# A change to a kernel

A Trainium2 kernel in raw Bass. Each change is traced through the code before it is run; then its result is given, and at the end why.

## The inputs

From the reference program:

~~~python
D_MODEL = 1024
BATCH = 1
SEQ = 512
DEPTH = 1
CHUNK = 64
POOL_WIDTH = D_MODEL // 2
POOL_GROUPS = 4
POOL_GROUP_DIM = POOL_WIDTH // POOL_GROUPS
POOL_WINDOWS = (2, 4, 8, 16)
CONV_WIDTH = D_MODEL // 2
CONV_K = 31
D_FF = 4 * D_MODEL
IN_COLS = POOL_WIDTH + 2 * CONV_WIDTH + 2 * D_MODEL
EPS = 1e-6
DEPTH_2 = 2
N_A_LAYERS = DEPTH_2 // 2
N_B_LAYERS = DEPTH_2 - N_A_LAYERS
A_HEADS = 8
A_DK = 128
A_DV = 128
A_CONV = 4
A_CHUNK = 64
A_QK = A_HEADS * A_DK
A_V = A_HEADS * A_DV
A_IN = 2 * A_QK + 2 * A_V + 2 * A_HEADS
B_HEADS = 16
B_KV_HEADS = 4
B_GROUP = B_HEADS // B_KV_HEADS
B_DH = 64
B_WINDOW = 128
B_BLOCK = 128
FFN_DIM = 2816
FFN_CONV = 3
_drawn_inputs = setup_inputs
def setup_inputs(seed=0):
    out = dict(first_inputs(seed))
    for name, value in second_inputs(seed + 1).items():
        if name != "x":
            out[name + "_2"] = value
    return out
def setup_inputs(seed=0):
    import zlib
    import numpy as np
    out = dict(_drawn_inputs(seed))
    spreads = {}
    factors = {'conv_ln_b': 5.376,
     'a_onorm_2': 3.128,
     'kv_norm_2': 4.917,
     'kv_b_2': 5.575,
     'b_norm_2': 8.0,
     'b_b_q_2': 8.0,
     'b_b_o_2': 14.699,
     'f_conv_b_2': 4.492,
     'b_sinks_2': 8.0}
    for name, (base, spread) in spreads.items():
        noise = np.random.default_rng([zlib.crc32(name.encode()), seed]).standard_normal(out[name].shape)
        drawn = base * np.exp(spread * noise) if base else spread * noise
        out[name] = __import__('jax').numpy.asarray(drawn.astype(out[name].dtype))
    for name, factor in factors.items():
        out[name] = (out[name] * factor).astype(out[name].dtype)
    return out
~~~

## The kernel

This version passes the check below. Parts that the changes do not touch are left out, as marked.

~~~python
from contextlib import ExitStack
import numpy as np
import concourse.bass as bass
from concourse import mybir
from concourse.alu_op_type import AluOpType as ALU
ACT = mybir.ActivationFunctionType
F32 = mybir.dt.float32
F32R = mybir.dt.float32r
P = 128
T = 512
NCH = T // P
D = 1024
KT = D // P
EPS = 1e-6
# ... lines 15 to 17 left out
HEADS = 8
SLOTS = 4
# ... lines 20 to 26 left out
U_WO = U_BRANCH + 8
U_MLP = U_WO + 8
U_DELTA = U_MLP + 64
U_AOUT = U_DELTA + 32
U_FFN0 = U_AOUT + 8
MID_GROUPS = (8, 8, 6)
U_KV = U_FFN0 + sum(2 * g + 8 for g in MID_GROUPS)
U_Q = U_KV + 4
# ... lines 35 to 49 left out
C_ID = 0
# ... lines 51 to 59 left out
def build(nc, io):
    with ExitStack() as ctx:
        def sb(name, cols, dt=F32):
# ... lines 63 to 80 stand in the diff
            tag, _, kind = name.rpartition("_")
            if tag in NORMS and kind in KINDS:
                return "norm_" + kind, NORMS[tag][KINDS[kind]]
# ... lines 84 to 86 left out
        def S(name):
            name = shared(name)[0]
            if name not in sems:
                sems[name] = ctx.enter_context(nc.semaphore(name))
            return sems[name]
        X = sb("X", KT * T)
        pairA = (sb("A_hi", KT * T, F32R), sb("A_lo", KT * T, F32R))
        pairB = (sb("B_hi", KT * T, F32R), sb("B_lo", KT * T, F32R))
# ... lines 95 to 102 left out
        mhalf = sb("mhalf", 2 * NCH)
        R = sb("R", T)
        SQ = sb("SQ", 2 * T)
        SS = sb("SS", T)
        tok = sb("tok", 64)
# ... lines 108 to 110 left out
        rowp, tailw = small[:, 0:48], small[:, 48:48 + KT * 16]
        pw = (sb("pw_hi", 512, F32R), sb("pw_lo", 512, F32R))
        ps = [ctx.enter_context(nc.psum_tensor(f"ps{b}", [P, 512], F32)) for b in range(8)]
        def par_col(name, k=0):
            c = _cols[name][0] + k
            return par[:, c:c + 1] if isinstance(c, int) else par[:, bass.ds(c, 1)]
        def tile(buf, m, n=1):
            return buf[:, m * T:(m + n) * T] if isinstance(m, int) else buf[:, bass.ds(m * T, n * T)]
        ident = cst[:, C_ID:C_ID + P]
# ... lines 120 to 122 left out
        def carve(n):
            nonlocal o
            o += n
            assert o <= NSCR, (o, NSCR)
            return scr[:, o - n:o]
# ... lines 128 to 152 left out
        def count(name, n):
            return n + CREDIT.get(name, 0) + shared(name)[1]
# ... lines 155 to 157 left out
        def rnd(base, i):
            assert base % SLOTS == 0
            return base // SLOTS + i
        def split_hi(act, r, s):
# ... lines 162 to 165 left out
        def split_lo(dve, r, s):
# ... lines 167 to 170 left out
        def ahead(eng, split, r, k):
            split(eng, r + (k + LEAD) // SLOTS, (k + LEAD) % SLOTS)
# ... lines 173 to 176 left out
        def blocks(pe, bank, s, pair, first, n, at=0, wait=None):
            for k in range(n):
# ... lines 179 to 181 left out
                hi, lo = tile(pair[0], first + k), tile(pair[1], first + k)
# ... lines 183 to 186 left out
        def part_blocks(pe, bank, s, pair, first, end, total=KT, wait=None):
            for k in range(first, end):
# ... lines 189 to 191 left out
                hi, lo = tile(pair[0], k), tile(pair[1], k)
# ... lines 193 to 196 left out
        def two_units(pe, r, pair, wait, late, n=KT):
            for s in range(2):
                unit_wait(pe, r, s)
                part_blocks(pe, s, s, pair, 0, n - late, n, wait)
            for s in range(2):
                part_blocks(pe, s, s, pair, n - late, n, n, wait).then_inc(S(f"unit_done{s}"), 1)
        def open_bank(s, spare):
            return s if s < 2 else spare + s - 2
        def open_segment(pe, r, s, pair, first, end, wait, spare):
            if first == 0:
                pe.wait_ge(S(f"w_hi{s}"), count(f"w_hi{s}", r + 1))
                pe.wait_ge(S(f"w_lo{s}"), count(f"w_lo{s}", r + 1))
                if s < 2:
                    pe.wait_ge(S(f"evac{s + 2}"), count(f"evac{s + 2}", r))
            last = part_blocks(pe, open_bank(s, spare), s, pair, first, end, KT, wait)
            if end == KT:
                last.then_inc(S(f"unit_done{s}"), 1)
        def open_row(pe, tag):
            pe.wait_ge(S(tag + "_rt"), count(tag + "_rt", 1))
            spread(pe, tok[:, NCH:2 * NCH], 3).then_inc(S(tag + "_row"), 1)
        def open_loaded(pe, r, pair, tag, spare):
            wait = pair_wait(tag)(pe)
            for q in range(4):
                for s in range(q):
                    open_segment(pe, r, s, pair, 2 * q, 2 * q + 2, wait, spare)
                if q < 3:
                    open_segment(pe, r, q, pair, 0, 2 * q + 2, wait, spare)
            token_sums(pe, tag, KT, 2)
            open_segment(pe, r, 3, pair, 0, KT - 2, wait, spare)
            pe.wait_ge(S("cst_in"), count("cst_in", 16))
            open_row(pe, tag)
# ... lines 228 to 255 stand in the diff
            pe.wait_ge(S(f"evac{s}"), count(f"evac{s}", r))
            blocks(pe, s % 2, s, pair, 0, KT).then_inc(S(f"unit_done{s}"), 1)
        def unit(pe, r, s, pair, n=KT, wait=None):
            unit_wait(pe, r, s)
            blocks(pe, s % 2, s, pair, 0, n, wait=wait).then_inc(S(f"unit_done{s}"), 1)
        def evac_wait(eng, r, s):
            eng.wait_ge(S(f"unit_done{s}"), count(f"unit_done{s}", r + 1))
        def norm_act(act, tag, g, pair, xready, splits=False):
# ... lines 264 to 270 left out
        def square(act, tag, m, src, scale=1.0):
            if m > 1:
                act.wait_ge(S(tag + "_ss"), count(tag + "_ss", max(1, m - 2)))
            nc.scalar.activation(tile(SQ, m % 2), src, ACT.Square, scale=scale).then_inc(S(tag + "_sq"), 1)
        def norm_lo(dve, tag, g, pair, m):
            dve.wait_ge(S(tag + "_hi"), count(tag + "_hi", m + 1))
            nc.vector.scalar_tensor_tensor(out=tile(pair[1], m), in0=tile(X, m), scalar=par_col(g, m),
                                           in1=tile(pair[0], m).bitcast(F32), op0=ALU.mult, op1=ALU.subtract)\
                .then_inc(S(tag + "_lo"), 1)
# ... lines 280 to 297 left out
        def token_sums(pe, tag, n, bank):
            sums_early(pe, tag, n, bank)
            sums_last(pe, tag, n, bank)
# ... lines 301 to 304 left out
        def token_rsqrt(pool, tag):
            pool.wait_ge(S(tag + "_ms"), count(tag + "_ms", 1))
            nc.gpsimd.tensor_tensor(tok[:, NCH:2 * NCH], tok[:, 0:NCH], mhalf[:, 0:NCH], ALU.pow)\
                .then_inc(S(tag + "_rt"), 1)
# ... lines 309 to 317 left out
        def norm_row(act, tag, bank=2):
            act.wait_ge(S(tag + "_row"), count(tag + "_row", 1))
            nc.scalar.activation(R[:], ps[bank + 1][:], ACT.Copy).then_inc(S(tag + "_R"), 1)
        def pair_wait(tag):
            def wait(pe):
# ... lines 323 to 337 left out
        AC = [carve(T) for _ in range(2)]
# ... lines 339 to 343 left out
        DT, EG, QD = carve(T), carve(T), carve(T)
# ... lines 345 to 351 left out
        HC = HEADS * NCH
        BA = carve(NCH * 16)
        BAv = BA.rearrange("p (c n) -> p n c", c=NCH)
        BETA, G, NGC, EGC, EGL, EKD, Z1, Z2 = (carve(HC) for _ in range(8))
        NEA = carve(HEADS)
        TK = carve(32)
        SUMK, SUMQ, SUMO = carve(NCH), carve(NCH), carve(NCH)
        GROW = carve(P)
        SQO = carve(T)
        gc_rows = nc.dram_tensor("gc_rows", (HEADS, T), F32, kind="Internal").ap()
# ... lines 362 to 376 left out
        def chunk(ap, c):
            return ap[:, c * P:(c + 1) * P]
# ... lines 379 to 504 left out
        def conv_c0(act, h, k):
            act.wait_ge(S(f"evac{k}"), count(f"evac{k}", rnd(U_DELTA, h) + 1))
            nc.scalar.activation(AC[k % 2], AU[k % 2][:, APAD:APAD + T], ACT.Copy,
                                 scale=half[:, bass.ds(8 + (k * 8 + h) * 4 + 3, 1)]).then_inc(S("d_c0"), 1)
        def conv_tanh(act, h, k):
            at = head_count(h)
            if k < 3:
                act.wait_ge(S("d_tap"), at("d_tap", 3 * (k + 1)))
            else:
                act.wait_ge(S(f"evac{k}"), count(f"evac{k}", rnd(U_DELTA, h) + 1))
            nc.scalar.activation(AT[k % 2], AC[k % 2], ACT.Tanh).then_inc(S("d_th"), 1)
        def conv_act(act, h, k):
            if k < 3:
                conv_c0(act, h, k)
            conv_tanh(act, h, k)
# ... lines 520 to 574 left out
        def conv_dve(dve, h, k, step, bank=None):
            at = head_count(h)
            v = nc.vector
            if step == 0:
                evacuate(dve, rnd(U_DELTA, h), k, AU[k % 2][:, APAD:APAD + T], 1.0, R[:], bank=bank)
            elif step < 4:
                tap = 3 - step
                if step == 1:
                    dve.wait_ge(S("d_c0"), at("d_c0", k + 1))
                else:
                    dve.wait_ge(S("d_tap"), at("d_tap", 3 * k + step - 1))
                v.scalar_tensor_tensor(out=AC[k % 2], in0=AU[k % 2][:, tap:tap + T],
                                       scalar=half[:, bass.ds(8 + (k * 8 + h) * 4 + tap, 1)],
                                       in1=AC[k % 2], op0=ALU.mult, op1=ALU.add).then_inc(S("d_tap"), 1)
            else:
                dve.wait_ge(S("d_th"), at("d_th", k + 1))
                out = [KQv[:, :, 1, :], KQv[:, :, 0, :], v3(VT)][k]
                v.scalar_tensor_tensor(out=out, in0=v3(AT[k % 2]), scalar=1.0, in1=v3(AC[k % 2]),
                                       op0=ALU.add, op1=ALU.mult).then_inc(S("d_qkv"), 1)
# ... lines 594 to 724 left out
        def evacuate(dve, r, k, out, scalar, in1, op1=ALU.mult, op0=ALU.mult, bank=None):
            evac_wait(dve, r, k)
            return nc.vector.scalar_tensor_tensor(out=out, in0=ps[k % 2 if bank is None else bank][:], scalar=scalar, in1=in1,
                                                  op0=op0, op1=op1).then_inc(S(f"evac{k}"), 1)
        def residual_pe(pe, base, pair, wait, n=KT, late=2, begun=False):
# ... lines 730 to 737 left out
        def residual_act(act, base, tag, g, pair, end=False):
# ... lines 739 to 748 left out
        def residual_dve(dve, base, tag, g, pair, bias=None, end=False):
# ... lines 750 to 763 left out
        def ffn_bases(base):
            first = 0
            for n in MID_GROUPS:
                yield base, base + 2 * n, first, n
                base, first = base + 2 * n + 8, first + n
        def hidden_rounds(eng, base, first, n, one_round, opened=1):
# ... lines 770 to 775 left out
        def ffn_pe(pe, L, base, inpair, mid, ntag, end=False):
# ... lines 777 to 791 left out
        def ffn_act(act, L, base, mid, ntag, next_tag, next_g, next_pair, end=False):
            t = f"f{L}"
            for up, down, first, n in ffn_bases(base):
                def one_round(i, begin):
# ... lines 796 to 806 stand in the diff
                        if not begin or k > 1:
                            act.wait_ge(S(t + "_prod"), count(t + "_prod", q))
                        if side == 0:
                            w3, b = half[:, bass.ds(104 + q * 3 + 2, 1)], half[:, bass.ds(170 + q, 1)]
                        else:
                            w3, b = par_col(f"f_conv{L}", (22 + q) * 3 + 2), par_col(f"f_bias{L}", 22 + q)
                        nc.scalar.activation(FC[side], FU[side][:, FPAD:FPAD + T], ACT.Identity, scale=w3, bias=b)\
                            .then_inc(S(t + "_c0"), 1)
                        if side == 0:
                            act.wait_ge(S(t + "_tap"), count(t + "_tap", 4 * q + 2))
                            nc.scalar.activation(FT, FC[0], ACT.Tanh).then_inc(S(t + "_th"), 1)
# ... lines 818 to 828 left out
        def ffn_dve(dve, L, base, mid, ntag, next_tag, next_g, next_pair, end=False):
# ... lines 830 to 835 left out
            for u in FU:
                v.memset(u[:, 0:FPAD], 0.0).then_inc(S(t + "_pad"), 1)
# ... lines 838 to 843 stand in the diff
                        r = rnd(up, i)
                        if begin and k == 0:
                            dve.wait_ge(S(ntag + "_R"), count(ntag + "_R", 1))
                            dve.wait_ge(S(t + "_pad"), count(t + "_pad", 2))
# ... lines 848 to 854 stand in the diff
                            v.scalar_tensor_tensor(out=FC[0], in0=FT, scalar=1.0, in1=FC[0], op0=ALU.add,
                                                   op1=ALU.mult).then_inc(S(t + "_gate"), 1)
# ... lines 857 to 880 left out
        def ffn_pool(pool, L, base, mid):
            t = f"f{L}"
            for up, down, first, n in ffn_bases(base):
                with pool.Fori(0, n // 2) as i:
                    for j in range(2):
                        pool.wait_ge(S(t + "_hi"), count(t + "_hi", first + 2 * i + j + 1))
                        nc.gpsimd.tensor_tensor(tile(mid[1], 2 * i + j), PR[j],
                                                    tile(mid[0], 2 * i + j).bitcast(F32), ALU.subtract)\
# ... lines 889 to 895 stand in the diff
        SC = [carve(2 * T) for _ in range(2)]
        PT = [carve(2 * T) for _ in range(2)]
        MX = carve(64)
        DD = carve(T)
# ... lines 900 to 903 left out
        def scores_pe(pe, j):
# ... lines 905 to 908 left out
            for b in range(NCH):
                lo = max(b - 1, 0) * P
# ... lines 911 to 925 left out
        def values_pe(pe, j):
# ... lines 927 to 929 left out
            for b in range(NCH):
                if b % 2 == 0:
                    pe.wait_ge(S("s_pt"), count("s_pt", 2 * j + b // 2 + 1))
                for half_ in range(0 if b else 1, 2):
                    key = (b - 1 + half_) * P + 64 * e
                    col = b * 256 + half_ * P
                    last = pe.matmul(ps[6 + t % 2][64 * e:64 * e + 64, b * P:(b + 1) * P], VA_T[t % 2][:, key:key + 64],
                                     PT[e][:, col:col + P], start=half_ == 0 or b == 0, stop=half_ == 1)
            if e:
# ... lines 939 to 953 stand in the diff
            def part(m, first, end):
                s = m % SLOTS
                if m < KT:
                    if first == 0:
                        unit_wait(pe, rnd(U_Q, m // SLOTS), s)
                    last = part_blocks(pe, m % 2, s, pairB, first, end)
                    if end == KT:
                        last.then_inc(S(f"unit_done{s}"), 1)
                elif first == 0:
# ... lines 963 to 969 stand in the diff
                if j < 2 * KT - 1:
# ... lines 971 to 977 left out
            residual_pe(pe, U_BO, pairA, wait_o, late=2, begun=True)
        def attention_act(act):
# ... lines 980 to 995 stand in the diff
                den = MX[:, 8 * e:8 * e + 8]
                neg = MX[:, 16 + 4 * e:20 + 4 * e]
                a.activation(MX[:, 24 + 4 * e:28 + 4 * e], neg, ACT.Exp, bias=rowp[:, 16 + j:17 + j])\
# ... lines 999 to 1004 left out
            for j in range(2 * KT):
# ... lines 1006 to 1008 left out
                for n in range(2):
                    act.wait_ge(S("s_tr"), count("s_tr", 2 * j + n + 1))
                    lo = 0 if n else P
# ... lines 1012 to 1015 left out
                if e:
                    act.wait_ge(S("s_o"), count("s_o", t + 1))
                    a.activation(tile(pairA[0], t), ps[6 + t % 2][:], ACT.Copy).then_inc(S("t_hi"), 1)
            residual_act(act, U_BO, "n_f1", "f_norm1", pairB)
        def attention_dve(dve):
# ... lines 1021 to 1045 stand in the diff
                if t:
                    dve.wait_ge(S("q_t"), count("q_t", t))
                evacuate(dve, r, k, AW, 1.0, R[:])
                dve.wait_ge(S(f"evac{k}"), count(f"evac{k}", r + 1))
                v.tensor_scalar(QT[t % 2], AW, par_col("b_q", t), 0.125, ALU.add, ALU.mult).then_inc(S("q_t"), 1)
            def maxima(j):
                e = j % 2
                for n in range(2):
                    dve.wait_ge(S("s_p"), count("s_p", 2 * j + n + 1))
                    lo = 0 if n else P
# ... lines 1056 to 1060 left out
                v.tensor_reduce(mx, sc3(e), mybir.AxisListType.X, ALU.max).then_inc(S("s_mx"), 1)
# ... lines 1062 to 1099 left out
        def second_block_pe(pe):
            wait_na = pair_wait("na")(pe)
            for k in range(KT):
                for s in range(2):
                    open_segment(pe, rnd(U_DELTA, 0), s, pairA, k, k + 1, wait_na, 4)
                if k == 0:
                    pe.wait_ge(S("pw_lo"), count("pw_lo", 2))
                hi, lo = tile(pairA[0], k), tile(pairA[1], k)
                c = slice(k * 16, (k + 1) * 16)
                pe.matmul(ps[6][0:16, :], TW[0][:, c], hi, start=k == 0, stop=False)
# ... lines 1110 to 1123 stand in the diff
            pe.matmul(ps[6][:, 128:128 + HC], ones[:], G, start=True, stop=True).then_inc(S("g_sum"), 1)
            for c in range(NCH):
                pe.matmul(chunk(ps[2], c), G[:, c:c + 1].broadcast_to([P, P]), tri, start=True, stop=True)
            pe.matmul(ps[7][0:HC, 0:P], G, tri, start=True, stop=True).then_inc(S("g_sum"), 1)
            for s in range(2, SLOTS):
                pe.wait_ge(S(f"evac{s}"), count(f"evac{s}", rnd(U_DELTA, 0) + 1))
            token_major_kq(pe, head_count(0))
            pe.wait_ge(S("g_done"), count("g_done", 4))
            pe.wait_ge(S("ekd_sub"), count("ekd_sub", 1))
# ... lines 1133 to 1135 left out
            residual_pe(pe, U_AOUT, pairB, o_wait(pe), late=1, begun=True)
# ... lines 1137 to 1140 left out
        def second_block_act(act):
            a = nc.scalar
            act.wait_ge(S("row_in"), 32)
            a.activation(TW[0], tailw, ACT.Copy).then_inc(S("pw_hi"), 1)
# ... lines 1145 to 1178 stand in the diff
            delta_act(act, HEADS - 1, False)
            residual_act(act, U_AOUT, "nf0", "f_norm0", pairA)
            ffn_act(act, 0, U_FFN0, pairB, "nf0", "kv", "kv_norm", pairA)
            attention_act(act)
            ffn_act(act, 1, U_FFN1, pairA, "n_f1", "fin", None, None, end=True)
        def second_block_dve(dve):
            v = nc.vector
            for u in AU:
                v.memset(u[:, 0:APAD], 0.0).then_inc(S("zeros"), 1)
# ... lines 1188 to 1232 stand in the diff
            delta_dve(dve, HEADS - 1, False)
            residual_dve(dve, U_AOUT, "nf0", "f_norm0", pairA)
            ffn_dve(dve, 0, U_FFN0, pairB, "nf0", "kv", "kv_norm", pairA)
            attention_dve(dve)
            ffn_dve(dve, 1, U_FFN1, pairA, "n_f1", "fin", None, None, end=True)
# ... lines 1238 to 1259 left out
        def _(sp):
            sp.dma_start(par[:], io["par"]).then_inc(S("par_in"), 16)
            for q in range(SLOTS):
                sp.dma_start(tile(X, 2 * q, 2), io["xT"][:, 2 * q * T:2 * (q + 1) * T]).then_inc(S(f"x_in{q}"), 16)
# ... lines 1264 to 1279 left out
        def _(pe):
# ... lines 1281 to 1299 left out
            for g in range(4):
                pe.wait_ge(S("pooled_lo"), count("pooled_lo", g + 1))
                c = slice(g * P, (g + 1) * P)
                hi, lo = tile(pairB[0], g), tile(pairB[1], g)
# ... lines 1304 to 1327 left out
            for k in range(4):
                pair_wait("ln")(pe)(k)
                for s in range(2):
                    for half_ in range(2):
                        c = slice(s * 1024 + (4 * half_ + k) * P, s * 1024 + (4 * half_ + k + 1) * P)
                        hi, lo = tile(pairB[0], k), tile(pairB[1], k)
# ... lines 1334 to 1350 left out
                    open_by_tile(pe, rnd(U_MLP, 0), pairA, "n1", 6)
# ... lines 1352 to 1368 left out
        def _(act):
# ... lines 1370 to 1406 left out
            for g in range(4):
                act.wait_ge(S("mix_done"), count("mix_done", g + 1))
                nc.scalar.activation(tile(pairB[0], 4 + g), ps[4 + g][:], ACT.Copy,
                                     scale=par_col("pool_scale", g)).then_inc(S("mixed_hi"), 1)
# ... lines 1411 to 1416 left out
            for j in range(4):
# ... lines 1418 to 1420 left out
                nc.scalar.activation(TG[:, (j % 2) * T:(j % 2 + 1) * T], tile(CV, j), ACT.Identity,
                                     scale=half[:, j:j + 1], bias=half[:, 4 + j:5 + j]).then_inc(S("ln_y"), 1)
# ... lines 1423 to 1426 left out
                nc.scalar.activation(tile(pairB[0], j), tile(CV, j), ACT.Copy).then_inc(S("ln_hi"), 1)
# ... lines 1428 to 1433 left out
            act.dma_start(X[:], io["xT"]).then_inc(S("x_back"), 16)
            act.wait_ge(S("br_lo"), count("br_lo", 8))
            for i in range(2):
                for k in range(SLOTS):
                    m = 4 * i + k
                    ahead(act, split_hi, rnd(U_WO, i), k)
                    evac_wait(act, rnd(U_WO, i), k)
                    nc.scalar.activation(tile(Y, m), ps[k % 2][:], ACT.Copy, scale=0.5).then_inc(S(f"evac{k}"), 1)
                    act.wait_ge(S(f"evac{k}"), count(f"evac{k}", rnd(U_WO, i) + 1))
                    square(act, "post0", m, tile(Y, m))
# ... lines 1444 to 1457 stand in the diff
                        act.wait_ge(S("mlp_sq"), count("mlp_sq", n - 1))
                        bank = open_bank(k, 6) if opened else k % 2
# ... lines 1460 to 1464 left out
                for i in range(2):
                    for k in range(SLOTS):
                        ahead(act, split_hi, rnd(U_MLP, g * 4 + 2 + i), k)
                        if last:
                            act.wait_ge(S(f"evac{k}"), count(f"evac{k}", rnd(U_MLP, g * 4 + 2 + i) + 1))
                            square(act, "post1", 4 * i + k, tile(Y, 4 * i + k))
# ... lines 1471 to 1476 left out
        def _(dve):
# ... lines 1478 to 1482 left out
            v.memset(mhalf[:, NCH:2 * NCH], 0.5).then_inc(S("const"), 1)
            v.memset(VP, 0.0).then_inc(S("zeros"), 1)
# ... lines 1485 to 1613 left out
            def add_normed(tag, xtag, g, bank, next_tag, next_g):
                dve.wait_ge(S(tag + "_row"), count(tag + "_row", 1))
                for m in range(KT):
# ... lines 1617 to 1622 left out
                    v.tensor_tensor(tile(X, m), tile(X, m), t, ALU.add).then_inc(S(xtag), 1)
                    if m:
                        norm_lo(dve, next_tag, next_g, pairA, m - 1)
                norm_lo(dve, next_tag, next_g, pairA, KT - 1)
            ahead(dve, split_lo, rnd(U_MLP, 0), 0)
            token_mean(dve, "post0", 4, D)
            ahead(dve, split_lo, rnd(U_MLP, 0), 1)
# ... lines 1630 to 1639 stand in the diff
                        t = TG[:, (k % 2) * T:(k % 2 + 1) * T]
                        if not (first and 4 * i + k < 2):
# ... lines 1642 to 1654 left out
            with dve.Fori(1, 3) as g:
                mlp_group(g, False)
# ... lines 1657 to 1672 stand in the diff
            second_block_dve(dve)
        @block.gpsimd
        def _(pool):
            g_ = nc.gpsimd
# ... lines 1677 to 1682 left out
            step = 0
            for g, window in enumerate(POOL_WINDOWS):
                u = UP[g % 2]
                pool.wait_ge(S(f"evac{g}"), count(f"evac{g}", rnd(U_POOL, 0) + 1))
                pool.wait_ge(S("zeros"), count("zeros", 3))
                src, shift = u, 1
                while shift < window:
                    dst = PAB[step % 2]
                    lo = 2 * shift - 1
                    if step:
                        pool.wait_ge(S("pool_step"), count("pool_step", step))
# ... lines 1694 to 1697 left out
                pool.wait_ge(S("pool_step"), count("pool_step", step))
# ... lines 1699 to 1702 left out
                pool.wait_ge(S("pool_step"), count("pool_step", step))
                inv = cst[:, C_INV + 16 * g:C_INV + 16 * (g + 1)]
                g_.tensor_tensor(dst[:, 16:32], src[:, 16:32], inv, ALU.mult).then_inc(S("pool_step"), 1)
                step += 1
                pool.wait_ge(S("pool_step"), count("pool_step", step))
                g_.tensor_tensor(PO[g], dst[:, 16:UPW], u[:, 16:UPW], ALU.subtract).then_inc(S("pooled"), 1)
                pool.wait_ge(S("pooled"), count("pooled", g + 1))
            def conv_sum(i):
                for t in range(1, ACC_TAPS):
# ... lines 1712 to 1717 left out
                    g_.tensor_tensor(CVB, CTMP[:, 0:T] if t == 1 else CVB, tmp, ALU.add).then_inc(S("conv_acc"), 1)
# ... lines 1719 to 1735 left out
            token_rsqrt(pool, "post0")
            sum_squares(pool, "n1", KT)
            token_rsqrt(pool, "n1")
            with pool.Fori(0, 4) as g:
# ... lines 1740 to 1749 stand in the diff
    return b.transpose(1, 0, 2).reshape(P, n * P)
def _pack(inp):
    f = np.float32
    ws = np.zeros((U_END, P, 1024), f)
# ... lines 1754 to 1784 left out
        first = 0
# ... lines 1786 to 1840 left out
    row = np.concatenate([inp["a_A_log_2"][0], inp["a_dt_bias_2"][0], inp["b_sinks_2"][0][heads], -slopes[heads]])
# ... lines 1842 to 1859 left out
~~~

## The check

Each version is built for the chip and then run in the instruction-level simulator with its race detector on. The run must end, and the outputs must be finite and agree with the reference within bounds. A version can fail by a data race, a semaphore race, a deadlock, NaN or inf, wrong values, a read of memory that it has not written, or a refusal by the build. The simulator fills memory that was never written with NaN and refuses most reads of bytes that still belong to an earlier tile.

## Change 1, to the kernel above

~~~diff
--- before.py
+++ after.py
@@ -63,18 +63,19 @@
             return ctx.enter_context(nc.sbuf_tensor(name, [P, cols], dt))
         sems = {}
         NORMS = {}
-        so_far = {"one": 0, "sq": 0, "ss": 0, "hi": 0}
+        so_far = {"one": 0, "sq": 0, "ss": 0, "hi": 0, "row": 0}
         for tag, squared, split in (("n0", 8, 8), ("ln", 4, 4), ("post0", 8, 0), ("n1", 8, 8), ("post1", 8, 0),
                                     ("na", 8, 8), ("nf0", 8, 8), ("kv", 8, 8), ("bn", 0, 8), ("n_f1", 8, 8),
                                     ("fin", 8, 0)):
             NORMS[tag] = dict(so_far)
             NORMS[tag]["R"] = so_far.get("R", 0)
             so_far["one"] += squared > 0
+            so_far["row"] += squared > 0 and tag != "n1"
             so_far["sq"] += squared
             so_far["ss"] += max(squared - 2, 0)
             so_far["hi"] += split
-            so_far["R"] = NORMS[tag]["R"] + (tag in ("n0", "n1", "na", "nf0", "kv", "n_f1"))
-        KINDS = {"hi": "hi", "lo": "hi", "sq": "sq", "ss": "ss", "sum": "one", "ms": "one", "rt": "one", "row": "one",
+            so_far["R"] = NORMS[tag]["R"] + (tag in ("n0", "na", "nf0", "kv", "n_f1"))
+        KINDS = {"hi": "hi", "lo": "hi", "sq": "sq", "ss": "ss", "sum": "one", "ms": "one", "rt": "one", "row": "row",
                  "R": "R"}
         FFN_STEPS = dict(half=2, pad=2, c0=44, tap=88, th=22, gate=22, prod=22, hi=22, lo=22)
         def shared(name):
@@ -228,28 +229,23 @@
             open_segment(pe, r, 3, pair, KT - 2, KT, wait, spare)
         def open_by_tile(pe, r, pair, tag, spare):
             wait = pair_wait(tag)(pe)
-            for k in range(KT - 2):
-                for s in range(SLOTS):
+            for k in range(KT):
+                for s in range(3):
                     open_segment(pe, r, s, pair, k, k + 1, wait, spare)
-            for s in range(2):
-                open_segment(pe, r, s, pair, KT - 2, KT, wait, spare)
-                if s == 0:
-                    token_sums(pe, tag, KT, 2)
-            open_segment(pe, r, 2, pair, KT - 2, KT, wait, spare)
-            open_row(pe, tag)
-            open_segment(pe, r, 3, pair, KT - 2, KT, wait, spare)
+            token_sums(pe, tag, KT, 2)
+            open_segment(pe, r, 3, pair, 0, KT, wait, spare)
         def open_late(pe, r, pair, tag, spare, late=2):
             wait = pair_wait(tag)(pe)
-            for s in range(SLOTS):
-                if s == 2:
+            for s in range(3):
+                open_segment(pe, r, s, pair, 0, KT - late, wait, spare)
+                if s == 1:
                     sums_early(pe, tag, KT, 2)
-                elif s == 3:
+                elif s == 2:
                     sums_last(pe, tag, KT, 2)
-                open_segment(pe, r, s, pair, 0, KT - late, wait, spare)
-            for s in range(SLOTS):
+            for s in range(3):
                 open_segment(pe, r, s, pair, KT - late, KT, wait, spare)
-                if s == 0:
-                    open_row(pe, tag)
+            open_row(pe, tag)
+            open_segment(pe, r, 3, pair, 0, KT, wait, spare)
         def unit_after_opening(pe, r, s, pair):
             pe.wait_ge(S(f"w_hi{s}"), count(f"w_hi{s}", r + 1))
             pe.wait_ge(S(f"w_lo{s}"), count(f"w_lo{s}", r + 1))
@@ -796,11 +792,11 @@
                     for k in range(SLOTS):
                         r = rnd(up, i)
                         if begin and k == 0:
-                            for ahead_k in range(2):
+                            for ahead_k in range(SLOTS):
                                 ahead(act, split_hi, r, ahead_k)
                             norm_row(act, ntag)
                             act.wait_ge(S(t + "_half"), count(t + "_half", 2))
-                        if not begin or k > 1:
+                        if not begin:
                             ahead(act, split_hi, r, k)
                         q, side = first + 2 * i + k // 2, k % 2
                         act.wait_ge(S(f"evac{k}"), count(f"evac{k}", r + 1))
@@ -838,6 +834,8 @@
             for k in range(2):
                 ahead(dve, split_lo, rnd(base, 0), k)
             token_mean(dve, ntag, 2, D)
+            for k in range(2, SLOTS):
+                ahead(dve, split_lo, rnd(base, 0), k)
             for up, down, first, n in ffn_bases(base):
                 def one_round(i, begin):
                     for k in range(SLOTS):
@@ -848,7 +846,7 @@
                         q, side = first + 2 * i + k // 2, k % 2
                         evacuate(dve, r, k, FU[side][:, FPAD:FPAD + T], 1.0, R[:],
                                  bank=open_bank(k, 4) if begin else k % 2)
-                        if not begin or k > 1:
+                        if not begin:
                             ahead(dve, split_lo, r, k)
                         if side:
                             dve.wait_ge(S(t + "_th"), count(t + "_th", q + 1))
@@ -889,7 +887,7 @@
                                                         .then_inc(S(t + "_lo"), 1)
         o = 0
         KA = [carve(T) for _ in range(2)]
-        VF = carve(T)
+        VFS = [carve(T) for _ in range(2)]
         VA_T = [carve(T) for _ in range(2)]
         QT = [carve(T) for _ in range(2)]
         AW = carve(T)
@@ -939,15 +937,12 @@
                 last.then_inc(S("s_o"), 1)
         def attention_pe(pe):
             open_late(pe, rnd(U_KV, 0), pairA, "kv", 6)
-            for m in range(2):
+            pe.wait_ge(S("bn_lo"), count("bn_lo", 8))
+            def values_by_token(m):
                 pe.wait_ge(S("v_f"), count("v_f", m + 1))
-                if m:
-                    pe.wait_ge(S("v_t"), count("v_t", m))
                 for c in range(NCH):
-                    last = pe.transpose(chunk(ps[4], c), chunk(VF, c), ident)
+                    last = pe.transpose(chunk(ps[4 + m], c), chunk(VFS[m], c), ident)
                 last.then_inc(S("v_tr"), 1)
-            pe.wait_ge(S("v_t"), count("v_t", 2))
-            pe.wait_ge(S("bn_lo"), count("bn_lo", 8))
             def wait_o(k):
                 pe.wait_ge(S("t_hi"), count("t_hi", k + 1))
                 pe.wait_ge(S("t_lo"), count("t_lo", k + 1))
@@ -963,7 +958,10 @@
                     unit_wait(pe, rnd(U_BO, 0), s)
                     part_blocks(pe, s, s, pairA, 0, KT - 2, wait=wait_o)
             unit_after_opening(pe, rnd(U_Q, 0), 0, pairB)
+            values_by_token(0)
+            values_by_token(1)
             part(1, 0, KT // 2)
+            pe.wait_ge(S("v_t"), count("v_t", 2))
             scores_pe(pe, 0)
             for j in range(2 * KT):
                 t, e = j // 2, j % 2
@@ -980,16 +978,15 @@
             a = nc.scalar
             for k in range(2):
                 ahead(act, split_hi, rnd(U_KV, 0), k)
+            for m in range(KT):
+                a.activation(tile(pairB[0], m), tile(X, m), ACT.Copy, scale=par_col("b_norm", m))\
+                    .then_inc(S("bn_hi"), 1)
+            for k in range(2, SLOTS):
+                ahead(act, split_hi, rnd(U_KV, 0), k)
             norm_row(act, "kv")
-            for k in range(SLOTS):
-                if k > 1:
-                    ahead(act, split_hi, rnd(U_KV, 0), k)
-                for m in (2 * k, 2 * k + 1):
-                    a.activation(tile(pairB[0], m), tile(X, m), ACT.Copy, scale=par_col("b_norm", m))\
-                        .then_inc(S("bn_hi"), 1)
             for m in range(2):
                 act.wait_ge(S("v_tr"), count("v_tr", m + 1))
-                a.activation(VA_T[m], ps[4][:], ACT.Copy).then_inc(S("v_t"), 1)
+                a.activation(VA_T[m], ps[4 + m][:], ACT.Copy).then_inc(S("v_t"), 1)
             def exps(j):
                 e = j % 2
                 act.wait_ge(S("s_mx"), count("s_mx", 2 * j + 2))
@@ -1021,25 +1018,24 @@
             v = nc.vector
             for k in range(2):
                 ahead(dve, split_lo, rnd(U_KV, 0), k)
+            for m in range(4):
+                norm_lo(dve, "bn", "b_norm", pairB, m)
             token_mean(dve, "kv", 2, D)
+            for m in range(4, KT):
+                norm_lo(dve, "bn", "b_norm", pairB, m)
+            for k in range(2, SLOTS):
+                ahead(dve, split_lo, rnd(U_KV, 0), k)
             for e in range(2):
                 v.memset(SC[e][:, 0:P], -FAR).then_inc(S("zeros"), 1)
                 v.tensor_copy(DD[:, e * 256:(e + 1) * 256], cst[:, C_DIST:C_DIST + 256]).then_inc(S("zeros"), 1)
             dve.wait_ge(S("zeros"), count("zeros", 9))
-            for k in range(SLOTS):
+            dve.wait_ge(S("kv_R"), count("kv_R", 1))
+            for k in (2, 3, 0, 1):
                 r = rnd(U_KV, 0)
-                if k > 1:
-                    ahead(dve, split_lo, r, k)
-                if k == 0:
-                    dve.wait_ge(S("kv_R"), count("kv_R", 1))
                 evacuate(dve, r, k, AW, 1.0, R[:], bank=open_bank(k, 6))
                 dve.wait_ge(S(f"evac{k}"), count(f"evac{k}", r + 1))
-                if k > 2:
-                    dve.wait_ge(S("v_tr"), count("v_tr", k - 2))
-                v.tensor_scalar(KA[k] if k < 2 else VF, AW, par_col("kv_b", k), None, ALU.add)\
+                v.tensor_scalar(KA[k] if k < 2 else VFS[k - 2], AW, par_col("kv_b", k), None, ALU.add)\
                     .then_inc(S("k_f" if k < 2 else "v_f"), 1)
-                for m in (2 * k, 2 * k + 1):
-                    norm_lo(dve, "bn", "b_norm", pairB, m)
                 dve.wait_ge(S("k_f" if k < 2 else "v_f"), count("k_f" if k < 2 else "v_f", k % 2 + 1))
             def q_tile(t):
                 r, k = rnd(U_Q, t // SLOTS), t % SLOTS
@@ -1110,14 +1106,15 @@
                 pe.matmul(ps[6][0:16, :], TW[0][:, c], lo, start=False, stop=False)
                 last = pe.matmul(ps[6][0:16, :], TW[1][:, c], hi, start=False, stop=k == KT - 1)
             last.then_inc(S("tail"), 1)
-            open_segment(pe, rnd(U_DELTA, 0), 2, pairA, 0, 2, wait_na, 4)
             token_sums(pe, "na", KT, 2)
-            open_segment(pe, rnd(U_DELTA, 0), 2, pairA, 2, KT, wait_na, 4)
-            open_row(pe, "na")
+            open_segment(pe, rnd(U_DELTA, 0), 2, pairA, 0, 3, wait_na, 4)
             pe.wait_ge(S("tail_copy"), count("tail_copy", 1))
             for c in range(NCH):
                 last = pe.transpose(ps[6][:, c * 16:(c + 1) * 16], DT[0:16, c * P:(c + 1) * P], ident[0:16, 0:16])
             last.then_inc(S("tail_tok"), 1)
+            open_segment(pe, rnd(U_DELTA, 0), 2, pairA, 3, 6, wait_na, 4)
+            open_row(pe, "na")
+            open_segment(pe, rnd(U_DELTA, 0), 2, pairA, 6, KT, wait_na, 4)
             open_segment(pe, rnd(U_DELTA, 0), 3, pairA, 0, KT, wait_na, 4)
             pe.wait_ge(S("g_tok"), count("g_tok", 1))
             pe.matmul(ps[6][:, 64:64 + HC], tri, G, start=True, stop=True)
@@ -1145,34 +1142,32 @@
             for k in range(2):
                 ahead(act, split_hi, rnd(U_DELTA, 0), k)
             norm_act(act, "na", "a_norm", pairA, lambda e, m: e.wait_ge(S("x2"), count("x2", m + 1)))
+            for k in range(2, SLOTS):
+                ahead(act, split_hi, rnd(U_DELTA, 0), k)
+            a.activation(NEA, rowp[:, 0:8], ACT.Exp).then_inc(S("g_act"), 1)
             norm_row(act, "na")
-            for k in range(SLOTS):
-                if k > 1:
-                    ahead(act, split_hi, rnd(U_DELTA, 0), k)
-                conv_act(act, 0, k)
-                if k == 0:
-                    a.activation(NEA, rowp[:, 0:8], ACT.Exp).then_inc(S("g_act"), 1)
-                elif k == 1:
-                    act.wait_ge(S("g_z"), count("g_z", 1))
-                    a.activation(Z2, Z1, ACT.Exp, scale=-1.0).then_inc(S("g_act"), 1)
-                    a.activation(BETA, BETA, ACT.Tanh, scale=0.5).then_inc(S("g_act"), 1)
-                    act.wait_ge(S("g_act"), count("g_act", 2))
-                    a.activation(Z2, Z2, ACT.Ln, bias=1.0).then_inc(S("g_act"), 1)
-                elif k == 2:
-                    act.wait_ge(S("g_sum"), count("g_sum", 1))
-                    a.activation(EGC, ps[6][:, 64:64 + HC], ACT.Exp).then_inc(S("g_done"), 1)
-                    a.activation(EGL, ps[6][:, 128:128 + HC], ACT.Exp).then_inc(S("g_done"), 1)
-                    a.activation(NGC, ps[6][:, 64:64 + HC], ACT.Copy, scale=-1.0).then_inc(S("g_done"), 1)
-                    act.wait_ge(S("ekd_sub"), count("ekd_sub", 1))
-                    a.activation(EKD, EKD, ACT.Exp).then_inc(S("g_done"), 1)
-                    act.wait_ge(S("g_sum"), count("g_sum", 2))
-                    act.wait_ge(S("tail_tok"), count("tail_tok", 1))
-                    a.activation(DT, ps[2][:], ACT.Copy).then_inc(S("d_gb"), 16)
-                    a.activation(GROW[0:HC, :], ps[7][0:HC, 0:P], ACT.Copy).then_inc(S("g_act"), 1)
-                    act.wait_ge(S("g_act"), count("g_act", 5))
-                    act.dma_start(gc_rows.rearrange("h (c t) -> (h c) t", c=NCH), GROW[0:HC, :])\
-                        .then_inc(S("gc_out"), 16)
+            act.wait_ge(S("g_z"), count("g_z", 1))
+            a.activation(Z2, Z1, ACT.Exp, scale=-1.0).then_inc(S("g_act"), 1)
+            a.activation(BETA, BETA, ACT.Tanh, scale=0.5).then_inc(S("g_act"), 1)
+            act.wait_ge(S("g_act"), count("g_act", 2))
+            a.activation(Z2, Z2, ACT.Ln, bias=1.0).then_inc(S("g_act"), 1)
+            conv_act(act, 0, 0)
+            conv_act(act, 0, 1)
+            act.wait_ge(S("g_sum"), count("g_sum", 2))
+            act.wait_ge(S("tail_tok"), count("tail_tok", 1))
+            a.activation(DT, ps[2][:], ACT.Copy).then_inc(S("d_gb"), 16)
+            a.activation(EGC, ps[6][:, 64:64 + HC], ACT.Exp).then_inc(S("g_done"), 1)
+            a.activation(EGL, ps[6][:, 128:128 + HC], ACT.Exp).then_inc(S("g_done"), 1)
+            a.activation(NGC, ps[6][:, 64:64 + HC], ACT.Copy, scale=-1.0).then_inc(S("g_done"), 1)
+            a.activation(GROW[0:HC, :], ps[7][0:HC, 0:P], ACT.Copy).then_inc(S("g_act"), 1)
+            act.wait_ge(S("g_act"), count("g_act", 5))
+            act.dma_start(gc_rows.rearrange("h (c t) -> (h c) t", c=NCH), GROW[0:HC, :]).then_inc(S("gc_out"), 16)
+            act.wait_ge(S("ekd_sub"), count("ekd_sub", 1))
+            a.activation(EKD, EKD, ACT.Exp).then_inc(S("g_done"), 1)
+            conv_c0(act, 0, 2)
             kq_squares(act, head_count(0))
+            conv_tanh(act, 0, 2)
+            conv_tanh(act, 0, 3)
             act.wait_ge(S("gc_out"), count("gc_out", 16))
             with act.Fori(0, HEADS - 1) as h:
                 delta_act(act, h, True)
@@ -1188,45 +1183,49 @@
             dve.wait_ge(S("tail"), count("tail", 1))
             v.tensor_copy(DT[0:16, :], ps[6][0:16, :]).then_inc(S("tail_copy"), 1)
             token_mean(dve, "na", 2, D)
-            dve.wait_ge(S("na_R"), count("na_R", 1))
-            dve.wait_ge(S("zeros"), count("zeros", 5))
+            for k in range(2, SLOTS):
+                ahead(dve, split_lo, rnd(U_DELTA, 0), k)
             def hc(ap):
                 return ap.rearrange("p (h c) -> p h c", c=NCH)
-            for k in range(SLOTS):
-                if k > 1:
-                    ahead(dve, split_lo, rnd(U_DELTA, 0), k)
-                for step in range((5, 5, 1, 0)[k]):
+            dve.wait_ge(S("na_rt"), count("na_rt", 1))
+            dve.wait_ge(S("tail_tok"), count("tail_tok", 1))
+            for c in range(NCH):
+                v.tensor_scalar(BA[:, c * 16:(c + 1) * 16], ps[6][:, c * 16:(c + 1) * 16],
+                                tok[:, NCH + c:NCH + c + 1], None, ALU.mult).then_inc(S("g_v"), 1)
+            dve.wait_ge(S("g_v"), count("g_v", 4))
+            v.tensor_copy(hc(BETA), BAv[:, 0:8, :]).then_inc(S("g_v"), 1)
+            v.tensor_tensor(hc(G), BAv[:, 8:16, :], rowp[:, 8:16].unsqueeze(2).broadcast_to([P, HEADS, NCH]),
+                            ALU.add).then_inc(S("g_v"), 1)
+            dve.wait_ge(S("g_v"), count("g_v", 6))
+            v.scalar_tensor_tensor(out=Z1, in0=G, scalar=-1.0, in1=G, op0=ALU.mult, op1=ALU.max)\
+                .then_inc(S("g_z"), 1)
+            def conv0(k, *steps):
+                for step in steps:
                     conv_dve(dve, 0, k, step, bank=open_bank(k, 4))
-                if k == 2:
-                    evacuate(dve, rnd(U_DELTA, 0), 3, AC[1], 0.5, R[:], bank=open_bank(3, 4))
-                if k == 1:
-                    dve.wait_ge(S("na_rt"), count("na_rt", 1))
-                    dve.wait_ge(S("tail_tok"), count("tail_tok", 1))
-                    for c in range(NCH):
-                        v.tensor_scalar(BA[:, c * 16:(c + 1) * 16], ps[6][:, c * 16:(c + 1) * 16],
-                                        tok[:, NCH + c:NCH + c + 1], None, ALU.mult).then_inc(S("g_v"), 1)
-                    dve.wait_ge(S("g_v"), count("g_v", 4))
-                    v.tensor_copy(hc(BETA), BAv[:, 0:8, :]).then_inc(S("g_v"), 1)
-                    v.tensor_tensor(hc(G), BAv[:, 8:16, :], rowp[:, 8:16].unsqueeze(2).broadcast_to([P, HEADS, NCH]),
-                                    ALU.add).then_inc(S("g_v"), 1)
-                    dve.wait_ge(S("g_v"), count("g_v", 6))
-                    v.scalar_tensor_tensor(out=Z1, in0=G, scalar=-1.0, in1=G, op0=ALU.mult, op1=ALU.max)\
-                        .then_inc(S("g_z"), 1)
-                elif k == 2:
-                    dve.wait_ge(S("g_act"), count("g_act", 4))
-                    v.scalar_tensor_tensor(out=Z1, in0=G, scalar=0.0, in1=Z2, op0=ALU.max, op1=ALU.add)\
-                        .then_inc(S("g_v"), 1)
-                    v.tensor_scalar(BETA, BETA, 0.5, 0.5, ALU.mult, ALU.add).then_inc(S("g_v"), 1)
-                    dve.wait_ge(S("g_v"), count("g_v", 8))
-                    v.tensor_tensor(hc(Z2), hc(Z1), NEA.unsqueeze(2).broadcast_to([P, HEADS, NCH]), ALU.mult)\
-                        .then_inc(S("g_v"), 1)
-                    dve.wait_ge(S("g_v"), count("g_v", 9))
-                    v.tensor_scalar(G, Z2, -1.0, None, ALU.mult).then_inc(S("g_tok"), 1)
-                    for step in range(1, 5):
-                        conv_dve(dve, 0, k, step)
-                    dve.wait_ge(S("g_sum"), count("g_sum", 1))
-                    dve.wait_ge(S("g_done"), count("g_done", 3))
-                    v.tensor_tensor(EKD, ps[6][:, 128:128 + HC], NGC, ALU.add).then_inc(S("ekd_sub"), 1)
+            dve.wait_ge(S("zeros"), count("zeros", 5))
+            dve.wait_ge(S("na_R"), count("na_R", 1))
+            conv0(0, 0)
+            conv0(1, 0)
+            dve.wait_ge(S("g_act"), count("g_act", 4))
+            v.scalar_tensor_tensor(out=Z1, in0=G, scalar=0.0, in1=Z2, op0=ALU.max, op1=ALU.add)\
+                .then_inc(S("g_v"), 1)
+            v.tensor_scalar(BETA, BETA, 0.5, 0.5, ALU.mult, ALU.add).then_inc(S("g_v"), 1)
+            dve.wait_ge(S("g_v"), count("g_v", 8))
+            v.tensor_tensor(hc(Z2), hc(Z1), NEA.unsqueeze(2).broadcast_to([P, HEADS, NCH]), ALU.mult)\
+                .then_inc(S("g_v"), 1)
+            dve.wait_ge(S("g_v"), count("g_v", 9))
+            v.tensor_scalar(G, Z2, -1.0, None, ALU.mult).then_inc(S("g_tok"), 1)
+            conv0(0, 1, 2, 3)
+            conv0(0, 4)
+            conv0(1, 1, 2, 3)
+            conv0(1, 4)
+            conv0(2, 0)
+            dve.wait_ge(S("d_qkv"), count("d_qkv", 2))
+            evacuate(dve, rnd(U_DELTA, 0), 3, AC[1], 0.5, R[:], bank=open_bank(3, 4))
+            dve.wait_ge(S("g_sum"), count("g_sum", 2))
+            dve.wait_ge(S("g_done"), count("g_done", 3))
+            v.tensor_tensor(EKD, ps[6][:, 128:128 + HC], NGC, ALU.add).then_inc(S("ekd_sub"), 1)
+            conv0(2, 1, 2, 3, 4)
             dve.wait_ge(S("g_done"), count("g_done", 4))
             with dve.Fori(0, HEADS - 1) as h:
                 delta_dve(dve, h, True)
@@ -1444,14 +1443,14 @@
             ahead(act, split_hi, rnd(U_MLP, 0), 0)
             ahead(act, split_hi, rnd(U_MLP, 0), 1)
             norm_act(act, "n1", "mlp_pre", pairA, lambda e, m: e.wait_ge(S("x1"), count("x1", m + 1)))
+            for k in range(2, SLOTS):
+                ahead(act, split_hi, rnd(U_MLP, 0), k)
             def mlp_group(g, first, last):
                 for i in range(2):
                     for k in range(SLOTS):
                         r = rnd(U_MLP, g * 4 + i)
                         opened = first and i == 0
-                        if opened and k == 0:
-                            norm_row(act, "n1")
-                        if not opened or k > 1:
+                        if not opened:
                             ahead(act, split_hi, r, k)
                         n = g * 8 + 4 * i + k
                         evac_wait(act, r, k)
@@ -1630,10 +1629,12 @@
             dve.wait_ge(S("x_back"), count("x_back", 16))
             add_normed("post0", "x1", "mix_post", 5, "n1", "mlp_pre")
             token_mean(dve, "n1", 2, D)
+            for k in range(2, SLOTS):
+                ahead(dve, split_lo, rnd(U_MLP, 0), k)
             def mlp_group(g, first):
                 for i in range(2):
                     for k in range(SLOTS):
-                        if not (first and i == 0) or k > 1:
+                        if not (first and i == 0):
                             ahead(dve, split_lo, rnd(U_MLP, g * 4 + i), k)
                         n = g * 8 + 4 * i + k
                         dve.wait_ge(S(f"evac{k}"), count(f"evac{k}", rnd(U_MLP, g * 4 + i) + 1))
@@ -1657,16 +1658,12 @@
             mlp_group(3, False)
             dve.wait_ge(S("pw_hi"), count("pw_hi", 2))
             v.tensor_tensor(TW[1], tailw, TW[0].bitcast(F32), ALU.subtract).then_inc(S("pw_lo"), 1)
-            r1, r2, r4 = tok[:, NCH:2 * NCH], tok[:, 8:12], tok[:, 12:16]
-            v.tensor_tensor(r2, r1, r1, ALU.mult).then_inc(S("r_power"), 1)
+            v.scalar_tensor_tensor(out=tok[:, 8:12], in0=tok[:, 0:NCH], scalar=EPS, in1=tok[:, 0:NCH],
+                                   op0=ALU.mult, op1=ALU.mult).then_inc(S("r_power"), 1)
             dve.wait_ge(S("r_power"), count("r_power", 1))
-            v.tensor_tensor(r4, r2, r2, ALU.mult).then_inc(S("r_power"), 1)
-            dve.wait_ge(S("r_power"), count("r_power", 2))
             dve.wait_ge(S("post1_sum"), count("post1_sum", 1))
-            v.scalar_tensor_tensor(out=tok[:, 16:20], in0=ps[4][:, 0:NCH], scalar=1.0 / D, in1=r4,
-                                   op0=ALU.mult, op1=ALU.mult).then_inc(S("r_power"), 1)
-            dve.wait_ge(S("r_power"), count("r_power", 3))
-            v.tensor_scalar(tok[:, 0:NCH], tok[:, 16:20], EPS, None, ALU.add).then_inc(S("post1_ms"), 1)
+            v.scalar_tensor_tensor(out=tok[:, 0:NCH], in0=ps[4][:, 0:NCH], scalar=1.0 / D, in1=tok[:, 8:12],
+                                   op0=ALU.mult, op1=ALU.add).then_inc(S("post1_ms"), 1)
             for k in range(2):
                 ahead(dve, split_lo, rnd(U_DELTA, 0), k)
             add_normed("post1", "x2", "mlp_post", 5, "na", "a_norm")
@@ -1740,10 +1737,7 @@
                 for m in range(8):
                     lo_part("mlp", m, MS[:, (m % 2) * T:(m % 2 + 1) * T], pairB, g * 8 + m + 1)
             sum_squares(pool, "post1", KT)
-            pool.wait_ge(S("post1_ms"), count("post1_ms", 1))
-            g_.tensor_tensor(tok[:, 20:24], tok[:, 0:NCH], mhalf[:, 0:NCH], ALU.pow).then_inc(S("post1_pow"), 1)
-            pool.wait_ge(S("post1_pow"), count("post1_pow", 1))
-            g_.tensor_tensor(tok[:, NCH:2 * NCH], tok[:, 20:24], tok[:, 8:12], ALU.mult).then_inc(S("post1_rt"), 1)
+            token_rsqrt(pool, "post1")
             second_block_pool(pool)
 def _blocks(w, k0, n, m):
     b = w[k0 * P:(k0 + n) * P, m * P:(m + 1) * P].reshape(n, P, P)
~~~

### Trace

1. Hunks in order.
 - Table: new "row" base without `n1`; "R" base without `n1`.
 - `open_by_tile` and `open_late`: unit 3 and the row move to the end (banks 0, 1, spare, spare+1; sums bank 2; row bank 3).
 - `ffn_act`, `ffn_dve`: the opening's `ahead` calls move early.
 - Scratch: `VF` becomes `VFS`, T columns more.
 - Attention: V transposes into banks 4 and 5, placed after Q unit 0; `bn` tiles of pairB made earlier; evacuation order 2, 3, 0, 1.
 - - Delta opening: sums, row, gates and convolution steps reordered on PE, ACT and DVE (banks 0 to 7).
 - MLP: `norm_row(act, "n1")` gone, `ahead` calls early.
 - post1: r-power chain replaced by EPS·ms² in `tok[:, 8:12]`; Pool uses `token_rsqrt`.

2. Counts. `open_row(pe, "n1")` and `norm_row(act, "n1")` both go, and the table drops one increment from "row" and one from "R". For `na`, the R base falls from 2 to 1 (only n0 before it), and its row base falls from 5 to 4 (n0, ln, post0, post1). "sum", "ms" and "rt" still count n1, and `token_mean(dve, "n1", 2, D)` and `token_rsqrt(pool, "n1")` remain. The only printed call of `open_by_tile` is for n1, so no other tag loses its row there. The counts agree.

3. Does the MLP still need R of n1? The old code computed r⁴·mean(y²)+EPS and then multiplied the result's −½ power by r², so y was already unnormalised and of degree two. The new value is mean(y²)+EPS·ms². With r = ms^−½, (mean(y²)+EPS/r⁴)^−½ equals r²·(r⁴·mean(y²)+EPS)^−½. `tok[:, 0:NCH]` is the input of the n1 `pow`, so it is ms with its EPS. The formulas are equal.

4. Is `tok[:, 0:NCH]` still ms, and safely overwritten? DVE's n1 `token_mean` writes it; the next DVE write is the post1 one. The `r_power` wait orders the read of old ms before that overwrite. Pool's n1 `pow` also reads it, and nothing now waits on n1's rt by itself. Pool then issues the `mlp` lo parts and `sum_squares(pool, "post1", KT)`, on which PE's post1 sum depends, and DVE waits `post1_sum`. The same Q7 core serves each partition in both Pool instructions, and it takes its share in order. The write comes after the read. `tok[:, NCH:2*NCH]` has no reader between n1 and post1 any more.

5. n1 squares: the removed row wait also kept ACT behind PE's sums. ACT next writes SQ in the last MLP group, after `evac_wait` for k=3 of the first round. Unit 3 now comes after `token_sums` on PE, and matmuls complete in order, so that wait covers it.

6. Deadlock in the n1 opening. The delta and kv openings call k=0,1 before their first use, which fits LEAD=2; the line is left out. Then k=0,1 give slots 2,3 of this round, and k=2,3 give slots 0,1 of the next, needing unit_done0 and 1. PE at k=0 needs w0 to w2; at k=7 it posts unit_done0, 1, 2 with no wait on an evacuation of this round. ACT's moved calls follow `norm_act`, so all hi tiles exist; DVE's follow `token_mean`, whose sums PE issues after unit 2. Slot 3 was split by k=1. No cycle.

7. `open_late`: PE runs units 0 to 2 up to KT−late, with the sums among them, then finishes them (unit_done0, 1), then the row. In `ffn_act` four `ahead` calls precede `norm_row`; k=0 makes slot 2, which PE wants first, and k=2,3 need only unit_done0, 1. DVE's k=0,1 precede `token_mean`. The later condition `if not begin` drops exactly those four calls, so none is doubled. Unit 3 writes spare+1 and the row bank 3, so they do not meet.

8. kv opening: ACT writes pairB[0] before the kv row. Could PE still read it as ffn0's mid? `ffn_act` ends by making the kv hi tiles from X, tile 7 included. Those follow DVE's evacuation of the last down unit; the inner lines are left out, but kv has 8 hi tiles in the table and each needs its final X. DVE's own writes into pairB[1] follow its own evacuations. `norm_lo` waits `bn_hi` m+1, and kv hi increments precede bn ones on the same engine. DVE's first four need ACT's hi tiles, which ACT makes before any wait on unit_done0. That closes too.

9. Evacuation 2, 3, 0, 1: k=2 goes AW → `VFS[0]` and v_f=1, k=3 → `VFS[1]` and v_f=2, then k_f 1 and 2. Each trip waits for its own result before AW is rewritten. PE's Q unit 0 waits evac0, which DVE reaches without PE, since unit 3 is already issued. PE then transposes into banks 4 and 5; ACT copies both, and `pe.wait_ge(S("v_t"), count("v_t", 2))` stands before `scores_pe(pe, 0)`, so no PE write behind that wait can overwrite either bank before the copies. q_t comes after both k_f on DVE. The waits inside `scores_pe` are left out, but QT must be awaited there, and that covers KA.

10. Space: the printed attention buffers total 18T+64 = 9280 columns plus any left-out ones; NSCR is left out, so no total can be formed. Growth is 2 KiB.

11. Delta PE: tail → sums → unit 2 part → `tail_copy` → transposes in bank 6 → unit 2 → row → unit 2 end → unit 3 → wait `g_tok`. DVE posts tail_copy before `token_mean`, and its ahead k=2,3 need unit_done0, 1, already posted. DVE reads bank 6 after tail_tok, and PE writes bank 6 next only after g_tok, which DVE posts later.

12. Gates. g_v runs 4, 6, 7, 8, 9 against waits 4, 6, 8, 9. g_act is NEA 1, Z2 2, BETA 3, Ln 4, GROW 5. ACT's Ln comes before `conv_act(act, 0, 0)`, so DVE's wait for 4 ends. DVE has then done conv0(0,0) and (1,0), and ACT's c0 for k=0 and 1 finds evac0 and evac1.

13. Convolution. DVE taps 1–3 for k=0, ACT tanh (d_tap 3), DVE step 4 (d_th 1); the same for k=1 with 6 and 2. conv0(2,0) overwrites AU[0] after d_c0 1 was awaited. Slot 3 goes into AC[1] after d_qkv 2, and ACT's tanh of AC[1] is behind d_th 2. Does ACT's `conv_c0(act, 0, 2)` overwrite AC[0] under DVE's step 4 of k=0? ACT first waits `ekd_sub`, which DVE posts after d_qkv 2. That wait also protects AT[0] and AT[1].

14. Bank 6 readers: ACT reads EGC, EGL, NGC (g_done 3), then DVE reads it for EKD after waiting 3; ACT meanwhile reads bank 7. `g_sum` 2 needs only g_tok on PE. DT is rewritten after tail_tok. ACT's wait for ekd_sub needs evac3, whose unit precedes g_tok. No cycle. The body of `kq_squares`, now before two tanh calls, is left out; d_qkv 2 is already met there. The banks of `token_major_kq` are left out; PE still waits evac2 and evac3 before it.

15. Weighing: counts, algebra, banks and waits close on the printed lines. The riskiest new access is `conv_c0(act, 0, 2)` into AC[0], closed by `act.wait_ge(S("ekd_sub"), count("ekd_sub", 1))`. What remains is unseen space in scratch and unseen helper bodies. The forecast is that the version passes.

Verdict before the run: it passes the check (chance of passing: 83 in 100).

### Result

The version failed with a data race.

~~~text
PsumBankConflict: PSUM bank conflict (core 0): PE WRITE(ps1) and the earlier DVE READ(ps1) both use PSUM bank 1, partitions 0-31, and nothing orders them: the earlier instruction is DVE instruction #1340 and engine PE is only synchronized with DVE instructions through #1338.
Prior Instruction I-12595 : DVE TensorScalarPtr wait:S[unit_done1]>=56 out=[dt.float32@scr_set+4096:[[10260, 128], [1, 512]]] in=[dt.float32@ps1_set:[[512, 128], [1, 512]], 1, dt.float32@R_set:[[512, 128], [1, 512]]] op0=AluOpType.mult reverse0=False op1=AluOpType.mult reverse1=False apply_transpose=False is_tensor_scalar_addr=False is_scalar_tensor_tensor=True is_tensor_tensor_scan=False negate_second_output=False  update:S[evac1]++1
Current Instruction I-5387 :  PE Matmult wait:S[evac3]>=56 out=[dt.float32@ps1_set:[[512, 128], [1, 512]]] in=[dt.float32r@B_hi_set:[[4096, 128], [1, 512]], dt.float32r@w_hi_set+1024:[[4096, 128], [1, 128]]] start_tensor_calc=True stop_tensor_calc=False tile_size=(128, 128) tile_position=(0, 0) 
~~~

## Trying a fix

The prior instruction is DVE's evacuation of K unit 1: it waits `unit_done1` >= 56, reads `ps1` into `AW` (scratch column 8T = 4096) and raises `evac1`. The current one is PE's first matmul of `part(1, 0, KT // 2)`, writing bank 1 from `pairB` behind only `evac3` >= 56. In the rotation, unit 3 is bank 1's previous user, but `open_late` put unit 3 in bank 7 and unit 1 in bank 1. The old evacuation order 0, 1, 2, 3 made `evac3` imply `evac1`. The change's `for k in (2, 3, 0, 1):` breaks that. PE's `evac0` wait reaches DVE #1338, the addition into `KA[0]` is #1339, and the bank 1 read is #1340. PE must await `evac1` before Q unit 1. Waiting there keeps the new order, which gives V early.

~~~diff
--- before.py
+++ after.py
@@ -961,4 +961,5 @@
             values_by_token(0)
             values_by_token(1)
+            pe.wait_ge(S("evac1"), count("evac1", rnd(U_Q, 0)))
             part(1, 0, KT // 2)
             pe.wait_ge(S("v_t"), count("v_t", 2))
~~~

The wait counts kv unit 1's evacuation, so the bank 1 read precedes PE's write. DVE reaches it without further PE work, because all four kv units are already issued. The next `evac1` increment needs Q unit 1, which follows the wait. Bank 0 is covered by `evac0`, banks 6 and 7 by `v_f`; the other openings still evacuate in ascending order. No count or space changes. The remaining risk is a later fault in attention that this stop hid. Chance of passing: 88 in 100.

The patched version passed the check.

The run confirms that `evac1`, awaited before `part(1, 0, KT // 2)`, removes the conflict and that no later fault was hidden; the patched version was not run on a chip. The patch cures the fault. Q unit 1 can no longer start before the last KV evacuation, but the order 2, 3, 0, 1 and the early V transposes stay. The other printed openings evacuate in ascending order and need no added wait.

## Why change 1 failed

A bank's new writer must come after every other engine's last read of the same bank and quadrant. The rule comes from the Trainium skill's PSUM page, which makes a PE write meeting a VectorE read in one bank and quadrant a hardware error.

Before the change, the waits on `v_t` 2 and `bn_lo` 8 ahead of Q also followed the slot 1 read. The moved V and `bn` work lost that second cover.

A chip is exposed, though unit 0's matmuls may usually give DVE time (not run).

The trace in hindsight. Step 9 went wrong. It traced the order 2, 3, 0, 1 for AW, `VFS`, the counts and Q unit 0's `evac0`, then passed to `v_t` and `scores_pe`. It never asked what guards `part(1, 0, KT // 2)`, the first write to bank 1 after the KV opening.

The printed code pointed there. `open_segment` waits `evac{s + 2}` for slots 0 and 1, the two-bank rotation in which slot 3 precedes slot 1 in bank 1. `unit_after_opening` exists to wait `evac{s}` instead, yet in `attention_pe` only slot 0 uses it. `part` calls `unit_wait`, whose lines are left out; the message shows its wait on `evac3`. Nothing printed before it on PE follows the slot 1 read: `evac0` and both `v_f` counts are raised earlier, and `bn_lo` 8 now comes before every KV evacuation. The patched version adds that one wait.

Step 15 then named `conv_c0` as the riskiest access and declared banks closed. Step 1 also says that both opening helpers move the row to the end; in `open_by_tile` the row is removed, as step 2 says, which has no part in this fault. The recounts in steps 2, 10 and 12 hold.

To carry over. When a change reorders the evacuations of PSUM banks, list the next writer of each bank and check that it comes after some wait which that bank's last read precedes in the new order. The wait may name that read or something ordered after it, but a slot that merely used to be evacuated later no longer serves.
